# A change to a kernel

A Trainium2 kernel in raw Bass. Each change is traced through the code before it is run; then its result is given, and at the end why.

## The inputs

From the reference program:

~~~python
D_MODEL = 1024
BATCH = 1
SEQ = 512
DEPTH = 1
DEC_BATCH = 8
DEC_SEQ = 4
PAST_LEN = 2048
PAGE_SIZE = 128
EPS = 1e-6
N_MEM = 256
POOL_WINDOWS = (2, 4, 8, 16)
POOL_GROUP = 128
POOL_WIDTH = POOL_GROUP * len(POOL_WINDOWS)
POOL_HIST = max(POOL_WINDOWS) - 1
MLA_HEADS = 8
Q_LORA = 384
KV_LORA = 256
QK_NOPE = 64
QK_ROPE = 32
V_HEAD = 64
ROPE_BASE = 10000.0
ATTN_BLOCK = 128
X_HEADS = 4
X_HEAD_DIM = 128
X_WIDTH = X_HEADS * X_HEAD_DIM
N_BRANCH = 3
SPLITS = (POOL_WIDTH, Q_LORA, KV_LORA, QK_ROPE, X_WIDTH)
IN_WIDTH = sum(SPLITS) + N_BRANCH * D_MODEL
PEER_HEADS = 8
N_KEYS = 128
N_EXPERTS = N_KEYS * N_KEYS
PEER_QDIM = 256
PEER_HALF = PEER_QDIM // 2
PEER_TOPK = 16
PEER_CHUNK = 128
kernel_name = 'pool_mla_memory_peer_hybrid_step'
~~~

The reference program's inputs, by name, type and shape:

~~~text
x_prompt: float32 [1, 512, 1024]
x_sample: float32 [8, 4, 1024]
cache_kv_latent: float32 [1, 160, 128, 256]
cache_k_rope: float32 [1, 160, 128, 32]
state_pool: float32 [1, 8, 15, 512]
cache_mem_k: float32 [1, 8, 256, 4, 128]
cache_mem_v: float32 [1, 8, 256, 4, 128]
page_table: int32 [8, 16]
mem_prompt: float32 [1, 256, 1024]
attn_norm: float32 [1, 1024]
w_in: float32 [1, 1024, 4768]
q_norm: float32 [1, 384]
kv_norm: float32 [1, 256]
w_q_up: float32 [1, 384, 8, 96]
w_uk: float32 [1, 256, 8, 64]
w_uv: float32 [1, 256, 8, 64]
w_pool_grp: float32 [1, 4, 128, 128]
pool_scale: float32 [1, 512]
mem_norm: float32 [1, 1024]
w_mem_k: float32 [1, 1024, 4, 128]
w_mem_v: float32 [1, 1024, 4, 128]
w_pool_out: float32 [1, 512, 1024]
w_mla_out: float32 [1, 512, 1024]
w_x_out: float32 [1, 512, 1024]
w_o: float32 [1, 1024, 1024]
ffn_norm: float32 [1, 1024]
w_peer_q: float32 [1, 1024, 8, 256]
peer_k1: float32 [1, 128, 128]
peer_k2: float32 [1, 128, 128]
peer_u: float32 [1, 16384, 1024]
peer_v: float32 [1, 16384, 1024]
final_norm: float32 [1024]
~~~

## The kernel

This version passes the check below. Parts that the changes do not touch are left out, as marked.

~~~python
from contextlib import ExitStack
import concourse.bass as bass
from concourse import mybir
from concourse.bass import DynSlice, IndirectOffsetOnAxis
ALU = mybir.AluOpType
ACT = mybir.ActivationFunctionType
F32 = mybir.dt.float32
U32 = mybir.dt.uint32
AX_X = mybir.AxisListType.X
P = 128
D = 1024
DK = D // P
EPS = 1e-6
NS = 32
# ... lines 15 to 19 left out
TILES = 1 + SEQ // P
# ... lines 21 to 32 left out
EH, NKEY, TOPK = 8, 128, 16
RING = 14
QUADS = P // 4
QJ = 2 * EH
# ... lines 37 to 51 left out
def stream_units():
    for j, (what, c, w) in enumerate(STREAM):
# ... lines 54 to 56 left out
        elif what in ("u", "qx"):
# ... lines 58 to 91 left out
def hybrid_step(nc, x_prompt, x_sample, cache_lat, cache_kr, state_pool, cache_mk, cache_mv, page_table,
# ... lines 93 to 96 left out
    with ExitStack() as ctx:
        sem = lambda name: ctx.enter_context(nc.semaphore(name))
        ARENA = 207 * 1024
        arena = ctx.enter_context(nc.sbuf_tensor("arena", [P, ARENA // 4], F32))
        bank = ctx.enter_context(nc.psum_tensor("bank", [P, 8, 512], F32))
# ... lines 102 to 167 left out
        psum_b = at(167, [SEQ + HIST])
        ssum_a = at(169.25, [NB, HIST + TS])
        ssum_b = at(170, [NB, HIST + TS])
        pages = at(115.75, [2 * 4, PGRP, LATW])
        wukT = at(45.5, [H, KL])
        qrot = at(52, [NB, H, TS])
        qlat = at(56, [2, NB, H, TS])
        latT = at(164, [2, 2, 512])
        krpT = at(172, [2, 512])
        scor = at(176, [2080])
        prob = at(184.25, [2080])
        probT = at(60, [17, NS])
        olat = at(203.5, [KL])
        olatT = at(54, [2, H, NB, TS])
        osmp = at(58, [512])
        smem = at(115.75, [4, 2, 2, 512])
        smT = at(147.75, [XH, MEM])
        sms = at(151.75, [XH, MEM])
        smpT = at(155.75, [XH, 2, TS])
        smo = at(156, [512])
        kT = at(170, [H, SEQ])
        vtm = at(158, [4, 512])
        mkT = at(166, [XH, MEM])
        prb = at(142, [3, 512])
        prbT = at(148, [2, 4, P])
        otm = at(152, [2, 512])
        wmg = at(62.5, [2, 3, 12, P])
        mgT = at(98.5, [DK, NT])
        sig = at(115.5, [2, 2, HALF])
        mtmp = at(119.75, [2, HALF])
        wo = at(122, [DK, D])
        hall = at(167, [TILES, D])
        hn = at(187, [TILES, D])
        hnT = at(20, [DK, NT])
        wpq = [at(37, [DK, P]), at(41, [DK, P]), at(6, [DK, P])]
        qp = at(45, [2, NT])
        keysT = at(49.25, [2, P])
        keys = at(50.25, [2, P])
        ring = [at(61 + 4 * i, [D]) for i in range(8)] + [at(133 + 4 * i, [D]) for i in range(RING - 8)]
        zw = at(93, [P, NS])
        sc_0 = at(157, [QJ, NKEY])
# ... lines 209 to 214 stand in the diff
        gates = at(4.75, [2, P])
        act_a = at(18, [2, P])
        act_g = at(2, [P])
        wts = at(2.5, [P])
        blockT = at(3.0, [NS])
        cand = at(56.5, [2, 256])
        onehot = at(58.5, [32, 16])
        val = at(51.25, [4, 16])
        vix = at(51.5, [4, 16], U32)
        vixf = at(51.75, [4, 16])
        top, top0 = at(52.0, [2, 16]), at(52.125, [2, 16])
        sel = at(52.25, [2, 16], U32)
        sela = at(52.375, [2, 16], U32)
        selb = at(52.5, [2, 16], U32)
        selaf = at(52.625, [2, 16])
        selbf = at(52.75, [2, 16])
        e1 = at(52.875, [2, 16])
        e2 = at(53.0, [2, 16])
        gexp = at(53.125, [2, 16])
        gs2 = at(53.25, [8])
        gr2 = at(53.375, [8])
        ld_const, ld_gain, ld_w, ld_state = sem("ld_const"), sem("ld_gain"), sem("ld_w"), sem("ld_state")
        zeroed = sem("zeroed")
        ld_x = [sem(f"ld_x{i}") for i in range(3)]
        sqrt_done, xs_done, xT_mm, xT_ev = map(sem, ("sqrt_done", "xs_done", "xT_mm", "xT_ev"))
        ld_ring = [sem(f"ld_ring{i}") for i in range(WRING)]
        st_mm, st_ev = sem("st_mm"), sem("st_ev")
        rstd_read, q_sqrt, q_norm_done, kr_done, c_mm, c_ev_d, c_ev_a = map(
            sem, ("rstd_read", "q_sqrt", "q_norm_done", "kr_done", "c_mm", "c_ev_d", "c_ev_a"))
        qu_mm, qu_ev, qu_rope, qt_mm, qt_ev = map(sem, ("qu_mm", "qu_ev", "qu_rope", "qt_mm", "qt_ev"))
        hi_mm, hi_ev, uo_mm, uo_ev, pool_d, pool_mm, pool_ev = map(
            sem, ("hi_mm", "hi_ev", "uo_mm", "uo_ev", "pool_d", "pool_mm", "pool_ev"))
        ld_pool = sem("ld_pool")
        uk_mm, uk_ev, ql_mm, ql_ev = map(sem, ("uk_mm", "uk_ev", "ql_mm", "ql_ev"))
        ld_page = [sem(f"ld_page{i}") for i in range(8)]
        pt_mm, pt_ev, pt_ed, ps_mm, ps_ev, ps_max, ps_exp, pp_mm, pp_ev, pv_free, pv_mm, pv_ev, po_mm, po_ev = map(
            sem, ("pt_mm", "pt_ev", "pt_ed", "ps_mm", "ps_ev", "ps_max", "ps_exp", "pp_mm", "pp_ev", "pv_free",
                  "pv_mm", "pv_ev", "po_mm", "po_ev"))
        so_mm, so_ev, sot_mm, sot_ev = map(sem, ("so_mm", "so_ev", "sot_mm", "sot_ev"))
        ld_sm0 = 16 * PGRP * NB // 2
        (mt_mm, mt_ev, ms_mm, ms_max, ms_exp, mp_mm, mp_ev, mo_mm, mo_ev, mx_mm, mx_ev) = map(
            sem, ("mt_mm", "mt_ev", "ms_mm", "ms_max", "ms_exp", "mp_mm", "mp_ev", "mo_mm", "mo_ev",
                  "mx_mm", "mx_ev"))
        kv_mm, kv_ev, krk_done = sem("kv_mm"), sem("kv_ev"), sem("krk_done")
        (at_mm, at_max, at_exp, at_tm, at_te, at_pv, at_oe, at_xm, at_xe) = map(
            sem, ("at_mm", "at_max", "at_exp", "at_tm", "at_te", "at_pv", "at_oe", "at_xm", "at_xe"))
        ld_mg = [sem(f"ld_mg{i}") for i in range(2)]
        mg_mm, mg_sig, mg_ev = sem("mg_mm"), sem("mg_sig"), sem("mg_ev")
        ld_wo, wo_mm, wo_ev = sem("ld_wo"), sem("wo_mm"), sem("wo_ev")
        hn_rep, h_sqrt, h_norm, hT_mm, hT_ev = map(sem, ("hn_rep", "h_sqrt", "h_norm", "hT_mm", "hT_ev"))
        ld_keys, key_mm, key_ev = sem("ld_keys"), sem("key_mm"), sem("key_ev")
        ld_pq = [sem(f"ld_pq{i}") for i in range(3)]
        pq_mm, pq_ev, sc_mm, sc_ev = map(sem, ("pq_mm", "pq_ev", "sc_mm", "sc_ev"))
        land = [sem(f"land{i}") for i in range(RING)]
        land0 = [16 * PGRP * NB // 2 if i < 8 else 0 for i in range(RING)]
        (tk_gap, tk_exp, id_next, idt_mm, idt_ev, gelu_done, w_done, wt_mm, z_zero, z_done, u_free, v_free,
         acc_free, hs_zero, ld_hs) = map(sem, (
# ... lines 272 to 277 stand in the diff
        block = ctx.enter_context(nc.Block())
        @block.sync
        def _(sp):
            n_store = 0
            def store(dst, src):
                nonlocal n_store
                n_store += 1
                sp.dma_start(dst, src).then_inc(stored, 16)
            def load_x(i):
                if i >= 3:
                    sp.wait_ge(xT_mm, 2 * (i - 2))
                dst = xin[:, i % 3]
                if i == 0:
                    sp.dma_start(dst[0:NS], x_sample.rearrange("b t d -> (b t) d")).then_inc(ld_x[0], 16)
                elif i < TILES:
                    sp.dma_start(dst, x_prompt[0, (i - 1) * P:i * P]).then_inc(ld_x[i % 3], 16)
                else:
                    m = i - TILES
                    sp.dma_start(dst, mem_prompt[0, m * P:(m + 1) * P]).then_inc(ld_x[i % 3], 16)
            def load_stream(j):
                what, c, w = STREAM[j]
                if j >= WRING:
                    last = max(n for n, u in enumerate(UNITS) if u[0] == j - WRING)
                    sp.wait_ge(st_mm, last + 1)
                if what in ("qkv", "u", "qx"):
                    c += {"qkv": OFF_CQ, "u": OFF_U, "qx": OFF_QX}[what]
                    src = w_in[0][:, c:c + w]
                else:
                    src = (w_mem_k if what == "mk" else w_mem_v)[0].rearrange("d h e -> d (h e)")[:, c:c + w]
                sp.dma_start(wring[:, j % WRING, :, 0:w], src.rearrange("(k p) n -> p k n", p=P)).then_inc(
                    ld_ring[j % WRING], 16)
            sp.dma_start(ident[:], c_ident.rearrange("a p n -> p a n")).then_inc(ld_const, 16)
            sp.dma_start(gattn[:], attn_norm[0].rearrange("(k p) -> p k", p=P), allow_slow_non_contiguous=True).then_inc(ld_const, 16)
            sp.dma_start(gmem[:], mem_norm[0].rearrange("(k p) -> p k", p=P), allow_slow_non_contiguous=True).then_inc(ld_const, 16)
            for i in range(3):
                load_x(i)
            load_stream(0)
            load_stream(1)
            for i in range(3, 7):
                load_x(i)
# ... lines 318 to 399 left out
            for i in range(2 * QJ):
                if i >= 3:
                    sp.wait_ge(pq_mm, i - 2)
                sp.dma_start(wpq[i % 3], wq[:, :, i % QJ]).then_inc(ld_pq[i % 3], 16)
            sp.wait_ge(pq_mm, 2 * QJ)
            sp.dma_start(gfin[:], final_norm.rearrange("(a d) -> a d", a=1).to_broadcast([P, D])).then_inc(ld_gain, 16)
            sp.wait_ge(hs_zero, 1)
            sp.wait_ge(wo_ev, 2 * TILES)
            for j in range(4):
                sp.dma_start(hs[32 * j:32 * j + 8], hall[8 * j:8 * j + 8, TILES - 1]).then_inc(ld_hs, 16)
            for p in range(TILES - 1):
                sp.wait_ge(f_out, p + 1)
                sp.dma_start(y_p[0, p * P:(p + 1) * P], hn[:, p]).then_inc(st_y, 16)
            sp.wait_ge(f_out, TILES)
            ys = y_s.rearrange("b t d -> (b t) d")
            for j in range(4):
                sp.dma_start(ys[8 * j:8 * j + 8], hn[32 * j:32 * j + 8, TILES - 1]).then_inc(st_y, 16)
# ... lines 417 to 421 left out
        def _(pool):
# ... lines 423 to 440 left out
            def gather(s, table, ix):
                pool.indirect_dma_start(out=ring[s % RING], out_offset=None, in_=table[0],
                                        in_offset=IndirectOffsetOnAxis(ap=ix, axis=0)).then_inc(land[s % RING], 16)
            for s, (kind, p, n) in enumerate(ORDER):
                if s == 8:
                    pool.wait_ge(wo_ev, 2 * TILES)
                    pool.memset(zw[:], 0.0).then_inc(z_zero, 1)
                if s >= RING:
                    was, pp, pn = ORDER[s - RING]
# ... lines 450 to 463 left out
        def _(pe):
# ... lines 465 to 482 left out
            def stream(n):
# ... lines 484 to 493 left out
                elif what in ("u", "qx"):
# ... lines 495 to 719 left out
            def prompt_kv(n):
# ... lines 721 to 726 left out
                elif n < 10:
# ... lines 728 to 820 left out
            def resid(i):
                t = (i + 1) % TILES
                for c in range(2):
                    n = 2 * i + c
                    if n >= 4:
                        pe.wait_ge(wo_ev, n - 3)
                    sum_k(bank[0:rows(t), n % 4], lambda k: mgT[:, k, cols(t)],
                          lambda k: wo[:, k, c * 512:(c + 1) * 512], DK).then_inc(wo_mm, 1)
            def turn_h(i):
                r = rows((i + 1) % TILES)
                pe.wait_ge(h_norm, i + 1)
            def turn_h(i):
                r = rows((i + 1) % TILES)
                pe.wait_ge(h_norm, i + 1)
                for c in range(2):
# ... lines 836 to 838 left out
                    for k in range(4):
                        last = turn(bank[:, 4 + n % 2, k * P:k * P + r], hn[0:r, i, (4 * c + k) * P:(4 * c + k + 1) * P], r)
                    last.then_inc(hT_mm, 1)
            def first_queries(q):
# ... lines 843 to 845 left out
                for a in range(4):
                    j = 4 * q + a
                    pe.wait_ge(ld_pq[j % 3], 16 * (j // 3 + 1))
                    sum_k(bank[:, 6, a * P:(a + 1) * P], lambda k: wpq[j % 3][:, k], lambda k: hnT[:, k, pcols(0)],
                          DK).then_inc(pq_mm, 1)
# ... lines 851 to 870 left out
            first_queries(1)
            resid(3)
            first_scores(1)
            turn_h(2)
            first_queries(2)
            resid(4)
            first_scores(2)
            turn_h(3)
            turn_h(4)
            first_queries(3)
            first_scores(3)
            def queries(j):
                i = QJ + j
                pe.wait_ge(ld_pq[i % 3], 16 * (i // 3 + 1))
                pe.wait_ge(pq_ev, 4 + max(j - 1, 0))
                sum_k(bank[:, 4 + j % 2, 0:REST], lambda k: wpq[i % 3][:, k], lambda k: hnT[:, k, P:NT],
                      DK).then_inc(pq_mm, 1)
            def key_scores(j):
                pe.wait_ge(pq_ev, 4 + j + 1)
                pe.wait_ge(sc_ev, 4 + j)
                for t in range(3):
                    pe.matmul(bank[:, 6, t * P:(t + 1) * P], qp[:, j % 2, t * P:(t + 1) * P], keysT[:, j % 2],
                              start=True, stop=True)
                pe.matmul(bank[0:NS, 7, 0:P], qp[:, j % 2, 3 * P:REST], keysT[:, j % 2], start=True,
                          stop=True).then_inc(sc_mm, 1)
            pe.wait_ge(hT_ev, 2 * TILES)
            for j in range(QJ + 1):
                if j < QJ:
                    queries(j)
                if j >= 1:
                    key_scores(j - 1)
            def turn_ids(p):
                pe.wait_ge(id_next, 4 * p + 4)
                if p >= 1:
                    pe.wait_ge(idt_ev, p)
                turn(bank[:, 4, 0:P], idF[:, p % 2], P).then_inc(idt_mm, 1)
            def turn_weights(p):
                pe.wait_ge(w_done, p + 1)
                if p >= 1:
                    pe.wait_ge(z_done, p)
# ... lines 911 to 918 stand in the diff
                    for s in at_slot:
# ... lines 920 to 926 stand in the diff
            turn_ids(0)
            pe.wait_ge(wo_ev, 2 * TILES)
            for p in range(TILES):
                if p < TILES - 1:
                    if p >= 1:
                        turn_ids(p)
                    turn_weights(p)
                weigh(p)
        @block.scalar
        def _(act):
            chain = 0
            def link(ins):
                nonlocal chain
                chain += 1
                ins.then_inc(act_chain, 1)
                act.wait_ge(act_chain, chain)
            def copy(dst, src, scale=1.0):
                return act.activation(dst, src, ACT.Copy, scale=scale)
            def root_mean(r, col, src, width):
                link(act.activation(junk[0:r, 0:width], src, ACT.Square, accum_out=ss[0:r, col:col + 1]))
                return act.activation(std[0:r, col:col + 1], ss[0:r, col:col + 1], ACT.Sqrt, scale=1.0 / width,
                                      bias=eps[0:r])
            act.wait_ge(zeroed, 5)
            def squares(i):
                act.wait_ge(ld_x[i % 3], 16 * (i // 3 + 1))
                r = NS if i == 0 else P
                root_mean(r, i, xin[0:r, i % 3], D).then_inc(sqrt_done, 1)
            def stream_out(n):
                j, what, c, w, m = UNITS[n]
                act.wait_ge(st_mm, n + 1)
                b = 4 + n % 4
                if what == "qkv":
                    last = copy(cqkv[0:rows(m), m, c:c + w], bank[0:rows(m), b, 0:w])
                elif what == "qx":
                    last = copy(qxT[:, c, m * HALF:(m + 1) * HALF], bank[:, b, 0:HALF])
                elif what == "u":
                    if m == 0:
                        copy(uS[:, c, :, HIST:HIST + TS], bank[:, b, 0:NS].rearrange("p (b t) -> p b t", t=TS))
                        copy(unew[:, c], bank[:, b, 0:NS])
                        last = copy(uP[:, c, HIST:HIST + HALF - NS], bank[:, b, NS:HALF])
                    else:
                        last = copy(uP[:, c, HIST + HALF - NS:HIST + SEQ], bank[:, b, 0:HALF])
                else:
                    last = copy(mkv[:, 0 if what == "mk" else 1, m, c:c + w], bank[:, b, 0:w])
# ... lines 971 to 987 left out
            def out_c(t):
# ... lines 989 to 991 left out
                copy(cT[:, :, cols(t)], bank[:, b, 0:2 * P].rearrange("p (k r) -> p k r", k=2)[:, :, 0:r])
                copy(krT[NOPE:QD, cols(t)], bank[NOPE:QD, b, 2 * P:2 * P + r]).then_inc(c_ev_a, 1)
# ... lines 994 to 999 left out
            for t in range(TILES + 1):
                if t < TILES:
# ... lines 1002 to 1004 left out
                    for c in range(2):
                        n = 2 * t + c
                        act.wait_ge(qu_mm, n + 1)
                        copy(qtm[0:r, t % 2, c * 384:(c + 1) * 384], bank[0:r, 4 + n % 4, 0:384]).then_inc(qu_ev, 1)
                if t >= 1:
                    r = rows(t - 1)
                    for c in range(2):
                        n = 2 * (t - 1) + c
                        act.wait_ge(qt_mm, n + 1)
                        copy(qT[0:QD, 4 * c:4 * c + 4, cols(t - 1)],
                             bank[0:QD, n % 4].rearrange("p (k r) -> p k r", k=4)[:, :, 0:r]).then_inc(qt_ev, 1)
            act.wait_ge(hi_mm, 1)
            for g in range(PG):
                last = copy(uS[:, g, :, 0:HIST], bank[:, 0, g * P:g * P + NB * HIST].rearrange("p (b t) -> p b t", b=NB))
            last.then_inc(hi_ev, 1)
            for n in range(4):
                act.wait_ge(uk_mm, n + 1)
                copy(wukT[0:NOPE, 2 * n:2 * n + 2].rearrange("p a b -> p (a b)"), bank[0:NOPE, n]).then_inc(uk_ev, 1)
            act.wait_ge(ql_mm, 1)
            for c in range(2):
                src = bank[:, 4].rearrange("p (h c b t) -> p c b h t", h=H, c=2, b=NB)[:, c]
                copy(qlat[:, c], src).then_inc(ql_ev, 1)
# ... lines 1027 to 1030 left out
            def turn_out(n):
# ... lines 1032 to 1034 left out
                copy(latT[:, n % 2, 0], bank[:, 0]).then_inc(pt_ev, 1)
            def score_out(b, g):
# ... lines 1037 to 1039 left out
                copy(scor[0:NS, g * 512:g * 512 + w], bank[0:NS, 3 + m % 2, 0:w]).then_inc(ps_ev, 1)
# ... lines 1041 to 1063 left out
            copy(moT[:, :, 0:NS], bank[:, 4, 0:4 * NS].rearrange("p (c n) -> p c n", c=4)).then_inc(sot_ev, 1)
            def mem_keys_out(b):
                if b >= 1:
                    act.wait_ge(ms_mm, b)
                for i in range(2):
                    act.wait_ge(mt_mm, 2 * b + i + 1)
                    copy(smT[:, 2 * i:2 * i + 2].rearrange("p a b -> p (a b)"), bank[:, i]).then_inc(mt_ev, 1)
            def prompt_kv_out(n):
# ... lines 1072 to 1074 left out
                elif n < 10:
# ... lines 1076 to 1078 left out
                copy(dst, bank[0:r, 4]).then_inc(kv_ev, 1)
            mem_keys_out(0)
            for b in range(NB + 2):
# ... lines 1082 to 1095 left out
                if b >= 2:
                    act.wait_ge(mx_mm, b - 1)
                    copy(xoT[:, :, (b - 2) * TS:(b - 1) * TS], bank[:, 7, 0:4 * TS].rearrange("p (c n) -> p c n", c=4)).then_inc(
                        mx_ev, 1)
            for u in range(len(ATT) + 6):
# ... lines 1101 to 1108 left out
                if 2 <= u <= len(ATT) + 1:
# ... lines 1110 to 1113 left out
                    copy(prbT[:, u % 2, 0:L // P].rearrange("p a b -> p (a b)"),
                         bank[:, 3 + u % 2, 0:L]).then_inc(at_te, 1)
                for g, (kind, q, _, end) in enumerate(GROUPS):
                    if u - 5 == end:
                        act.wait_ge(at_xm, g + 1)
                        dst = moT if kind == "mla" else xoT
                        copy(dst[:, :, cols(q + 1)], bank[:, 7].rearrange("p (c n) -> p c n", c=4)).then_inc(at_xe, 1)
            for n in range(3 * DK):
                act.wait_ge(mg_mm, n + 1)
                if n >= 2:
                    act.wait_ge(mg_ev, n - 1)
                b = 4 * (n % 2)
                act.activation(sig[:, n % 2], bank[:, b:b + 2, 0:HALF], ACT.Sigmoid).then_inc(mg_sig, 1)
            def resid_mean(i):
                t = (i + 1) % TILES
                act.wait_ge(wo_ev, 2 * (i + 1))
                if i >= 1:
                    act.wait_ge(h_norm, i)
                root_mean(rows(t), 0, hall[0:rows(t), i], D).then_inc(h_sqrt, 1)
            def turn_h_out(i):
                r = rows((i + 1) % TILES)
                for c in range(2):
                    n = 2 * i + c
                    act.wait_ge(hT_mm, n + 1)
                    copy(hnT[:, 4 * c:4 * c + 4, pcols(i)],
                         bank[:, 4 + n % 2].rearrange("p (k r) -> p k r", k=4)[:, :, 0:r]).then_inc(hT_ev, 1)
            def first_queries_out(q):
                act.wait_ge(pq_mm, 4 * (q + 1))
                if q >= 2:
                    act.wait_ge(sc_mm, q - 1)
                copy(qp[:, q % 2, 0:4 * P], bank[:, 6]).then_inc(pq_ev, 1)
            def first_scores_out(q):
                act.wait_ge(sc_mm, q + 1)
                copy(sc_0[:, 4 * q:4 * q + 4].rearrange("p a b -> p (a b)"), bank[:, 7]).then_inc(sc_ev, 1)
            def query_out(j):
                act.wait_ge(pq_mm, QJ + j + 1)
                act.wait_ge(sc_mm, 4 + j - 1)
                copy(qp[:, j % 2, 0:REST], bank[:, 4 + j % 2, 0:REST]).then_inc(pq_ev, 1)
            def scores_out(j):
                act.wait_ge(sc_mm, 4 + j + 1)
                q = j // 4
                copy(sc_r[:, :, j], bank[:, 6, 0:3 * P].rearrange("p (t k) -> p t k", k=P))
                copy(sc_s[32 * q:32 * q + 32, j % 4], bank[0:NS, 7, 0:P]).then_inc(sc_ev, 1)
            def picked_exp(n):
                act.wait_ge(tk_gap, n + 1)
                act.activation(gexp[:], top[:], ACT.Exp).then_inc(tk_exp, 1)
            def gelu(p):
                w = P if p < TILES - 1 else NS
                act.wait_ge(u_free, u_count(p, w - 1))
# ... lines 1163 to 1168 stand in the diff
                    act.wait_ge(z_zero, 1)
                else:
                    act.wait_ge(v_free, QUADS * p)
                w = 32 if p < TILES - 1 else 8
                dst = zw.rearrange("p (j i) c -> p j (i c)", j=4)[:, :, 0:33 * w - 32:33]
                src = bank[:, 5, 0:P] if p < TILES - 1 else blockT[:]
                copy(dst, src.rearrange("p (j i) -> p j i", j=4)).then_inc(z_done, 1)
            def final_mean(p):
                act.wait_ge(acc_free, p + 1)
                if p >= 1:
                    act.wait_ge(f_out, p)
                src = hall[:, p] if p < TILES - 1 else hs[:]
                root_mean(P, 0, src, D).then_inc(f_sqrt, 1)
            resid_mean(0)
            act.wait_ge(key_mm, 1)
            copy(keysT.rearrange("p a b -> p (a b)"), bank[:, 7, 0:2 * P]).then_inc(key_ev, 1)
            turn_h_out(0)
            first_queries_out(0)
            resid_mean(1)
            first_scores_out(0)
            resid_mean(2)
            turn_h_out(1)
            first_queries_out(1)
            picked_exp(0)
            resid_mean(3)
            first_scores_out(1)
            turn_h_out(2)
# ... lines 1196 to 1201 stand in the diff
            first_scores_out(3)
            picked_exp(1)
            for j in range(QJ + 1):
                if j < QJ:
                    query_out(j)
                if j >= 1:
                    scores_out(j - 1)
# ... lines 1209 to 1229 stand in the diff
            def link(ins):
                nonlocal chain
                chain += 1
                ins.then_inc(dve_chain, 1)
                dve.wait_ge(dve_chain, chain)
            tt, ts, stt = dve.tensor_tensor, dve.tensor_scalar, dve.scalar_tensor_tensor
            dve.wait_ge(zeroed, 5)
            dve.wait_ge(ld_const, 48)
            def scale_x(i):
                r = NS if i == 0 else P
                dve.wait_ge(sqrt_done, i + 1)
                link(dve.reciprocal(rstd[0:r, i:i + 1], std[0:r, i:i + 1]))
                ts(xin[0:r, i % 3], xin[0:r, i % 3], rstd[0:r, i:i + 1], None, ALU.mult).then_inc(xs_done, 1)
            def out_x(i):
                r = NS if i == 0 else P
                for c in range(2):
                    n = 2 * i + c
                    dve.wait_ge(xT_mm, n + 1)
                    src = bank[:, n % 4].rearrange("p (k r) -> p k r", k=4)[:, :, 0:r]
                    g = (gattn if i < TILES else gmem)[:, 4 * c:4 * c + 4].unsqueeze(2).to_broadcast([P, 4, r])
                    dst = xnT[:, 4 * c:4 * c + 4, cols(i)] if i < TILES else \
                        mnT[:, 4 * c:4 * c + 4, (i - TILES) * P:(i - TILES + 1) * P]
                    tt(dst, src, g, ALU.mult).then_inc(xT_ev, 1)
            for i in range(8):
                if i < 7:
                    scale_x(i)
                if i >= 1:
                    out_x(i - 1)
            dve.wait_ge(ld_gain, 16 * 10)
            for t in range(TILES):
                r = rows(t)
                dve.wait_ge(q_sqrt, 2 * t + 1)
                dve.reciprocal(rstd[0:r, 0:1], std[0:r, 0:1]).then_inc(rstd_read, 1)
                dve.wait_ge(rstd_read, 2 * t + 1)
                ts(cqkv[0:r, t, 0:QL], cqkv[0:r, t, 0:QL], rstd[0:r, 0:1], None, ALU.mult).then_inc(q_norm_done, 1)
                dve.wait_ge(q_sqrt, 2 * t + 2)
                dve.reciprocal(rstd[0:r, 1:2], std[0:r, 0:1]).then_inc(rstd_read, 1)
                dve.wait_ge(rstd_read, 2 * t + 2)
                stt(cqkv[0:r, t, QL:QL + KL], cqkv[0:r, t, QL:QL + KL], rstd[0:r, 1:2], gkv[0:r], ALU.mult,
                    ALU.mult).then_inc(q_norm_done, 1)
            def rope(dst, src, cos, sin, ta, tb):
                half = ROPE // 2
                x1, x2 = src[..., 0:half], src[..., half:ROPE]
                tt(ta[..., 0:half], x1, cos, ALU.mult)
                tt(ta[..., half:ROPE], x2, cos, ALU.mult)
                tt(tb[..., 0:half], x2, sin, ALU.mult)
                link(tt(tb[..., half:ROPE], x1, sin, ALU.mult))
                tt(dst[..., 0:half], ta[..., 0:half], tb[..., 0:half], ALU.subtract)
                return tt(dst[..., half:ROPE], ta[..., half:ROPE], tb[..., half:ROPE], ALU.add)
            rope(krp[:, :, NOPE:QD], cqkv[:, :, QL + KL:QL + KL + ROPE], trig[:, :, 0:16], trig[:, :, 16:32],
                 rot_a[:, 0:TILES], rot_b[:, 0:TILES]).then_inc(kr_done, 1)
            for t in range(TILES):
# ... lines 1282 to 1284 left out
                tt(qnT[:, :, cols(t)], src, gq.unsqueeze(2).to_broadcast([P, 3, r]), ALU.mult).then_inc(c_ev_d, 1)
# ... lines 1286 to 1300 left out
            for g in range(PG):
# ... lines 1302 to 1305 left out
                for step in range(g + 1):
# ... lines 1307 to 1309 left out
                    tt(dP[:, lo:n], sP[:, lo:n], sP[:, lo - sh:n - sh], ALU.add)
                    link(tt(dS[:, :, lo:], sS[:, :, lo:], sS[:, :, lo - sh:HIST + TS - sh], ALU.add))
                    sP, sS = dP, dS
                link(tt(sP[:, HIST:HIST + 16], sP[:, HIST:HIST + 16], cntfix[:, g], ALU.mult))
                stt(dT[:, g, NS:NT], sP[:, HIST:n], 1.0 / w, uP[:, g, HIST:n], ALU.mult, ALU.subtract)
                stt(dT[:, g, 0:NS].rearrange("p (b t) -> p b t", b=NB), sS[:, :, HIST:], 1.0 / w,
                    uS[:, g, :, HIST:], ALU.mult, ALU.subtract).then_inc(pool_d, 1)
# ... lines 1317 to 1326 left out
            def largest(b):
                dve.wait_ge(ps_ev, 5 * (b + 1))
                new = scor[0:NS, PAGES * PAGE:PAGES * PAGE + NS]
                link(tt(new, new, smask[0:NS, b], ALU.add))
                link(dve.reduce_max(smx0[0:NS, b:b + 1], scor[0:NS], AX_X))
                ts(smx[0:NS, b:b + 1], smx0[0:NS, b:b + 1], -MLA_SCALE, None, ALU.mult).then_inc(ps_max, 1)
            for b in range(NB + 1):
# ... lines 1334 to 1350 left out
                if b >= 1:
                    link(dve.reciprocal(srec[0:NS, a:a + 1], ssum[0:NS, a:a + 1]))
                    dve.wait_ge(pv_mm, a + 1)
                    ts(olat[0:NS], bank[0:NS, 7, 0:KL], srec[0:NS, a:a + 1], None, ALU.mult).then_inc(pv_ev, 1)
# ... lines 1355 to 1360 left out
            for b in range(NB + 1):
                if b < NB:
# ... lines 1363 to 1366 left out
                    ts(mmx[0:TS], mmx0[0:TS], -MEM_SCALE, None, ALU.mult).then_inc(ms_max, 1)
                if b >= 1:
# ... lines 1369 to 1379 left out
                    tt(smo[0:TS].rearrange("p (h e) -> p h e", h=XH), bank[0:TS, 6].rearrange("p (h e) -> p h e", h=XH),
                       mrec[0:TS].unsqueeze(2).to_broadcast([TS, XH, XD]), ALU.mult).then_inc(mo_ev, 1)
            for u in range(len(ATT) + 4):
                if u < len(ATT):
                    kind, q, h, L = ATT[u]
                    dve.wait_ge(at_mm, u + 1)
                    if kind == "mla":
                        d = bank[:, u % 3, L - P:L]
                        link(tt(d, d, causal[:], ALU.add))
                    link(dve.reduce_max(nmax0[:, u:u + 1], bank[:, u % 3, 0:L], AX_X))
                    ts(nmax[:, u:u + 1], nmax0[:, u:u + 1], -(MLA_SCALE if kind == "mla" else MEM_SCALE), None,
                       ALU.mult).then_inc(at_max, 1)
                for g, (kind, q, first, end) in enumerate(GROUPS):
                    if u - 4 == end:
# ... lines 1394 to 1399 left out
                        tt(otm[:, g % 2].rearrange("p (h e) -> p h e", h=n),
                           bank[:, 5 + g % 2].rearrange("p (h e) -> p h e", h=n),
                           rinv[:, first:end + 1].unsqueeze(2).to_broadcast([P, n, 512 // n]), ALU.mult).then_inc(at_oe, 1)
            for n in range(3 * DK):
# ... lines 1404 to 1407 left out
                if i == 0:
                    if f == 0:
                        dve.wait_ge(st_lat, 16 * 4)
                    tt(out, sig[:, n % 2], bank[:, b:b + 2, 0:HALF], ALU.mult).then_inc(mg_ev, 1)
                    dve.wait_ge(mg_ev, n + 1)
                else:
                    link(tt(mtmp[:], sig[:, n % 2], bank[:, b:b + 2, 0:HALF], ALU.mult))
                    tt(out, out, mtmp[:], ALU.add).then_inc(mg_ev, 1)
# ... lines 1416 to 1419 left out
            def resid(i):
                r = rows((i + 1) % TILES)
                for c in range(2):
# ... lines 1423 to 1425 left out
                    tt(part, part, bank[0:r, n % 4], ALU.add).then_inc(wo_ev, 1)
                dve.wait_ge(h_sqrt, i + 1)
                link(dve.reciprocal(rstd[0:r, i:i + 1], std[0:r, 0:1]))
                stt(hn[0:r, i], hall[0:r, i], rstd[0:r, i:i + 1], gffn[0:r], ALU.mult, ALU.mult).then_inc(h_norm, 1)
# ... lines 1430 to 1437 left out
            def pick_sides(n):
# ... lines 1439 to 1441 left out
                    src = sc_0[:, 4 * q:4 * q + 4]
                elif p < TILES - 1:
                    dve.wait_ge(sc_ev, 4 + 4 * q + 4)
                    src = sc_r[:, p - 1, 4 * q:4 * q + 4]
                else:
                    dve.wait_ge(sc_ev, 4 + QJ)
                    src = sc_s
                for a in range(4):
                    top16(val[:, a], vix[:, a], src[:, a])
                step(dve.tensor_copy(vixf[:], vix[:]))
            def pick_pairs(n):
                p, q = n // 4, n % 4
                for h in range(2):
                    step(tt(cand[:, h].rearrange("p (a b) -> p a b", a=16), val[:, 2 * h].unsqueeze(2).to_broadcast([P, 16, 16]),
                            val[:, 2 * h + 1].unsqueeze(1).to_broadcast([P, 16, 16]), ALU.add))
                for h in range(2):
                    top16(top0[:, h], sel[:, h], cand[:, h])
                tt(top[:], top0[:], top0[:, :, 0:1].to_broadcast([P, 2, 16]), ALU.subtract).then_inc(tk_gap, 1)
                ts(sela[:], sel[:], 4, None, ALU.logical_shift_right)
                step(ts(selb[:], sel[:], 15, None, ALU.bitwise_and))
                dve.tensor_copy(selaf[:], sela[:])
                step(dve.tensor_copy(selbf[:], selb[:]))
                for side, pos, dst in ((0, selaf, e1), (1, selbf, e2)):
                    step(tt(onehot[:], pos.rearrange("p a b -> p (a b)").unsqueeze(2).to_broadcast([P, 32, 16]),
                            iota16.unsqueeze(1).to_broadcast([P, 32, 16]), ALU.is_equal))
                    for h in range(2):
                        part = onehot[:, 16 * h:16 * h + 16]
                        last = tt(part, part, vixf[:, 2 * h + side].unsqueeze(1).to_broadcast([P, 16, 16]), ALU.mult)
                    step(last)
                    step(dve.reduce_sum(dst.rearrange("p a b -> p (a b)"), onehot[:], AX_X))
                mine = slice(32 * q, 32 * q + 32)
                stt(idF[:, p % 2, mine].rearrange("p (a b) -> p a b", a=2), e1[:], float(NKEY), e2[:], ALU.mult, ALU.add)
                stt(idU[:, p % 2, mine].rearrange("p (a b) -> p a b", a=2), e1[:], float(NKEY), e2[:], ALU.mult,
                    ALU.add).then_inc(id_next, 1)
                dve.wait_ge(tk_exp, n + 1)
                step(dve.reduce_sum(gs2[:, 0:2], gexp[:], AX_X))
                step(dve.reciprocal(gr2[:, 0:2], gs2[:, 0:2]))
                step(tt(gates[:, p % 2, mine].rearrange("p (a b) -> p a b", a=2), gexp[:],
                        gr2[:, 0:2].unsqueeze(2).to_broadcast([P, 2, 16]), ALU.mult))
            def pick(n):
# ... lines 1482 to 1491 stand in the diff
                    dve.wait_ge(idt_mm, p + 1)
                    dve.tensor_copy(idT[:, p % 2], bank[:, 4, 0:P]).then_inc(idt_ev, 1)
                else:
                    step(dve.transpose(blockT[:], idF[:, p % 2, 0:NS]))
                    dve.tensor_copy(idT[:, p % 2, 0:NS], blockT[:]).then_inc(idt_ev, 1)
            def weights(p):
                w = P if p < TILES - 1 else NS
                dve.wait_ge(gelu_done, p + 1)
                if p >= 1:
                    dve.wait_ge(wt_mm, p)
                mine = tt(wts[:, 0:w], act_g[:, 0:w], gates[:, p % 2, 0:w], ALU.mult)
                if p < TILES - 1:
                    mine.then_inc(w_done, 1)
                else:
                    step(mine)
                    dve.transpose(blockT[:], wts[:, 0:NS]).then_inc(wt_mm, 1)
            def add_sum(p):
                dve.wait_ge(v_free, QUADS * (p + 1) if p < TILES - 1 else QUADS * p + NS // 4)
# ... lines 1510 to 1516 stand in the diff
                    dve.wait_ge(ld_gain, 16 * 11)
                y = hall[:, p] if p < TILES - 1 else hs
                link(dve.reciprocal(rstd[:, 8 + p:9 + p], std[:, 0:1]))
                stt(hn[:, p], y, rstd[:, 8 + p:9 + p], gfin[:], ALU.mult, ALU.mult).then_inc(f_out, 1)
            resid(0)
            resid(1)
            pick_sides(0)
            resid(2)
            pick_pairs(0)
            resid(3)
            resid(4)
            dve.wait_ge(h_norm, TILES)
            for q in range(1, 4):
# ... lines 1530 to 1571 stand in the diff
        "page_table", "mem_prompt", "attn_norm", "w_in", "q_norm", "kv_norm", "w_q_up", "w_uk", "w_uv",
        "w_pool_grp", "pool_scale", "mem_norm", "w_mem_k", "w_mem_v", "w_pool_out", "w_mla_out", "w_x_out",
        "w_o", "ffn_norm", "w_peer_q", "peer_k1", "peer_k2", "peer_u", "peer_v", "final_norm"]
_OUTS = [(1, SEQ, D), (NB, TS, D), (1, 1, SEQ, KL), (1, 1, SEQ, ROPE), (1, 1, HIST, 512),
         (1, 1, MEM, XH, XD), (1, 1, MEM, XH, XD), (1, NB, TS, KL), (1, NB, TS, ROPE), (1, NB, HIST, 512)]
def shape_constants():
    import numpy as np
    f = np.float32
    p = np.arange(P)
    fold = ((p[:, None] % NS == p[None, :]) & (p[None, :] < NS)).astype(f)
    ident = np.stack([np.eye(P, dtype=f), fold])
    causal = np.where(p[None, :] <= p[:, None], 0.0, -1.0e30).astype(f)
    row_t, col = np.arange(NS) % TS, np.arange(NS)
    smask = np.full((NS, NB, NS), -1.0e30, f)
    for b in range(NB):
        own = (col[None, :] // TS == b) & (col[None, :] % TS <= row_t[:, None])
        smask[:, b][own] = 0.0
    inv = np.power(f(10000.0), -np.arange(16, dtype=f) / f(16)).astype(f)
    pos = np.zeros((TILES, P), f)
    pos[0, :NS] = 2048 + np.arange(NS) % TS
    pos[1:] = np.arange(SEQ).reshape(TILES - 1, P)
    ang = (pos[:, :, None] * inv).astype(f)
    trig = np.ascontiguousarray(np.concatenate([np.cos(ang), np.sin(ang)], -1).astype(f).transpose(1, 0, 2))
    w = np.array([2, 4, 8, 16], f)[:, None]
    cnt = np.broadcast_to((w / np.minimum(np.arange(16, dtype=f) + 1, w)).astype(f), (P, PG, 16)).copy()
    iota = np.broadcast_to(np.arange(16, dtype=f), (P, 16)).copy()
    return {"c_ident": ident, "c_causal": causal, "c_smask": smask, "c_trig": trig,
            "c_cnt": cnt, "c_iota": iota}
def kernel(**inputs):
    import numpy as _np
    import concourse.bacc as _bacc
    from concourse import mybir as _mybir
    from concourse.bass_utils import run_bass_kernel_spmd as _run
    nc = _bacc.Bacc("TRN2", target_bir_lowering=False, num_devices=1)
    arrays, args = {}, []
    for name in _INS:
        a = _np.ascontiguousarray(inputs[name])
        arrays[f"in_{name}_dram"] = a
        args.append(nc.dram_tensor(f"in_{name}_dram", a.shape, _mybir.dt.from_np(a.dtype), kind="ExternalInput").ap())
    for name, a in shape_constants().items():
        arrays[f"in_{name}_dram"] = a
# ... lines 1613 to 1618 left out
~~~

## The check

Each version is built for the chip and then run in the instruction-level simulator with its race detector on. The run must end, and the outputs must be finite and agree with the reference within bounds. A version can fail by a data race, a semaphore race, a deadlock, NaN or inf, wrong values, a read of memory that it has not written, or a refusal by the build. The simulator fills memory that was never written with NaN and refuses most reads of bytes that still belong to an earlier tile.

## Change 1, to the kernel above

~~~diff
--- before.py
+++ after.py
@@ -209,6 +209,7 @@
         sc_r = at(109, [3, QJ, NKEY])
         sc_s = at(165, [4, NKEY])
         hs = at(20, [D])
+        h_dot = bank[:, 2:4].rearrange("p a b -> p (a b)")
         idU = at(1, [2, P], U32)
         idF = at(54.5, [2, P])
         idT = at(55.5, [2, P], U32)
@@ -272,6 +273,7 @@
             "tk_gap", "tk_exp", "id_next", "idt_mm", "idt_ev", "gelu_done", "w_done", "wt_mm", "z_zero", "z_done",
             "u_free", "v_free", "acc_free", "hs_zero", "ld_hs"))
         f_sqrt, f_out = sem("f_sqrt"), sem("f_out")
+        h_in = sem("h_in")
         st_y = sem("st_y")
         stored, st_lat, st_pool = sem("stored"), sem("st_lat"), sem("st_pool")
         dve_chain, act_chain = sem("dve_chain"), sem("act_chain")
@@ -911,8 +913,8 @@
                 turn(bank[:, 5, 0:P], wts[:], P).then_inc(wt_mm, 1)
             def weigh(p):
                 pe.wait_ge(z_done, p + 1)
-                if p >= 2:
-                    pe.wait_ge(acc_free, p - 1)
+                if p >= 1:
+                    pe.wait_ge(acc_free, p)
                 quads = QUADS if p < TILES - 1 else NS // 4
                 for i in range(quads):
                     at_slot = [PLACE["v", p, 4 * i + j] for j in range(4)]
@@ -920,7 +922,7 @@
                         pe.wait_ge(land[s % RING], land0[s % RING] + 16 * (s // RING + 1))
                     for c in range(2):
                         for j in range(4):
-                            last = pe.matmul(bank[32 * j:32 * j + 32, 2 * (p % 2) + c], zw[:, 32 * j + i],
+                            last = pe.matmul(bank[32 * j:32 * j + 32, c], zw[:, 32 * j + i],
                                              ring[at_slot[j] % RING][:, c * 512:(c + 1) * 512],
                                              start=(i == 0), stop=(i == quads - 1))
                     last.then_inc(v_free, 1)
@@ -1163,6 +1165,13 @@
                 if p >= 1:
                     act.wait_ge(w_done, p)
                 act.activation(act_g[:, 0:w], act_a[:, p % 2, 0:w], ACT.Gelu).then_inc(gelu_done, 1)
+            def load_h(p):
+                if p == 0:
+                    act.wait_ge(wo_ev, 8)
+                    act.wait_ge(h_norm, 1)
+                elif p == TILES - 1:
+                    act.wait_ge(hn_rep, 1)
+                copy(h_dot, hn[:, p]).then_inc(h_in, 1)
             def spread(p):
                 act.wait_ge(wt_mm, p + 1)
                 if p == 0:
@@ -1196,6 +1205,7 @@
             first_queries_out(2)
             resid_mean(4)
             first_scores_out(2)
+            load_h(0)
             turn_h_out(3)
             turn_h_out(4)
             first_queries_out(3)
@@ -1209,21 +1219,15 @@
                 if j == 8:
                     picked_exp(2)
             picked_exp(3)
-            picked_exp(4)
-            gelu(0)
-            spread(0)
-            for p in range(1, TILES - 1):
-                for q in range(4):
-                    picked_exp(4 * p + q + 1)
-                    if p >= 2 and q == 0:
-                        final_mean(p - 2)
+            for p in range(TILES):
                 gelu(p)
+                if p < TILES - 1:
+                    load_h(p + 1)
                 spread(p)
-            final_mean(TILES - 3)
-            gelu(TILES - 1)
-            spread(TILES - 1)
-            final_mean(TILES - 2)
-            final_mean(TILES - 1)
+                if p < TILES - 1:
+                    for n in range(4 * p + 4, min(4 * p + 8, 4 * TILES - 3)):
+                        picked_exp(n)
+                final_mean(p)
         @block.vector
         def _(dve):
             chain = 0
@@ -1482,10 +1486,12 @@
                 pick_sides(n)
                 pick_pairs(n)
             def products(p, k0, k1):
+                if k0 == 0:
+                    dve.wait_ge(h_in, p + 1)
                 for k in range(k0, k1):
                     s = PLACE["u", p, k]
                     dve.wait_ge(land[s % RING], land0[s % RING] + 16 * (s // RING + 1))
-                    dve.tensor_tensor_reduce(ring[s % RING], ring[s % RING], hn[:, p], 1.0, 0.0, ALU.mult, ALU.add,
+                    dve.tensor_tensor_reduce(ring[s % RING], ring[s % RING], h_dot, 1.0, 0.0, ALU.mult, ALU.add,
                                              act_a[:, p % 2, k:k + 1]).then_inc(u_free, 1)
             def ids_out(p):
                 if p < TILES - 1:
@@ -1510,7 +1516,7 @@
                 if p == TILES - 1:
                     dve.wait_ge(ld_hs, 64)
                 y = hall[:, p] if p < TILES - 1 else hs
-                tt(y, y, bank[:, 2 * (p % 2):2 * (p % 2) + 2].rearrange("p a b -> p (a b)"), ALU.add).then_inc(acc_free, 1)
+                tt(y, y, bank[:, 0:2].rearrange("p a b -> p (a b)"), ALU.add).then_inc(acc_free, 1)
             def final_out(p):
                 dve.wait_ge(f_sqrt, p + 1)
                 if p == 0:
@@ -1530,42 +1536,29 @@
                 last = dve.tensor_copy(hn[32 * q:32 * q + 32, slot(0)], hn[0:32, slot(0)])
             last.then_inc(hn_rep, 1)
             dve.wait_ge(hn_rep, 1)
-            for p in range(TILES - 1):
-                for q in range(4):
-                    pick(4 * p + q + 1)
-                    if p == 0 and q == 3:
-                        products(0, 96, 108)
-                        ids_out(0)
-                        products(0, 108, P)
-                    elif p >= 1 and p < TILES - 1 and q == 2:
-                        products(p, 64, 92)
-                        products(p, 92, 96)
-                    elif p >= 1 and q == 3:
-                        products(p, 96, 104)
-                        ids_out(p)
-                        products(p, 104, P)
-                    elif p >= 2 and q == 0:
-                        products(p, 0, 8)
-                        add_sum(p - 2)
-                        products(p, 8, 24)
-                        final_out(p - 2)
-                        products(p, 24, 32)
-                    else:
-                        products(p, 32 * q, 32 * q + 32)
+            for q in range(4):
+                if q >= 1:
+                    pick(q)
+                if q == 3:
+                    products(0, 96, 108)
+                    ids_out(0)
+                    products(0, 108, P)
+                else:
+                    products(0, 32 * q, 32 * q + 32)
+            weights(0)
+            dve.wait_ge(pq_mm, 2 * QJ)
+            dve.memset(hs[:], 1.0).then_inc(hs_zero, 1)
+            for p in range(1, TILES):
+                w = P if p < TILES - 1 else NS
+                for n in range(4 * p, min(4 * p + 4, 4 * TILES - 3)):
+                    pick(n)
+                add_sum(p - 1)
+                products(p, 0, 8)
+                ids_out(p)
+                products(p, 8, 24)
+                final_out(p - 1)
+                products(p, 24, w)
                 weights(p)
-                if p == 0:
-                    dve.wait_ge(pq_mm, 2 * QJ)
-                    dve.memset(hs[:], 1.0).then_inc(hs_zero, 1)
-            products(TILES - 1, 0, 8)
-            add_sum(TILES - 3)
-            products(TILES - 1, 8, 20)
-            ids_out(TILES - 1)
-            products(TILES - 1, 20, 24)
-            final_out(TILES - 3)
-            products(TILES - 1, 24, NS)
-            weights(TILES - 1)
-            add_sum(TILES - 2)
-            final_out(TILES - 2)
             add_sum(TILES - 1)
             final_out(TILES - 1)
 _INS = ["x_prompt", "x_sample", "cache_kv_latent", "cache_k_rope", "state_pool", "cache_mem_k", "cache_mem_v",
~~~

### Trace

1. Hunks in order.
 - `h_dot` names PSUM banks 2 and 3 as [P, 1024] fp32.
 - The semaphore `h_in` is added.
 - `weigh(p)` waits `acc_free >= p` from p = 1 and always writes banks 0 and 1, where it used `2 * (p % 2) + c`.
 - ACT gains `load_h(p)`, which copies `hn[:, p]` to `h_dot`. `load_h(0)` is called after `first_scores_out(2)`.
 - The ACT tail becomes one loop of gelu, load_h(p+1), spread, picked_exp and final_mean.
 - `products` waits on `h_in` when k0 is 0 and reads `h_dot`.
 - `add_sum` reads banks 0 and 1.
 - The DVE tail is reordered: picks of tile p, add_sum(p-1), products(p), with ids_out(p) and final_out(p-1) among them, then weights(p).

2. Operand legality. `copy(h_dot, hn[:, p])` is an fp32 ACT write of 4 KiB per partition in PSUM, which ScalarE may make. `tensor_tensor_reduce(ring, ring, h_dot, ...)` has one SBUF and one PSUM tensor input. The Trainium skill's PSUM page allows VectorE at most one PSUM tensor input, and that is what is used. Shapes are [P, 1024] on both sides.

3. Are banks 2 and 3 free at `load_h(0)`? PE `resid` writes `bank[.., n % 4]` for n = 0..9, so banks 2 and 3 are last written at n = 6, 7. DVE evacuates them with `tt(part, part, bank[0:r, n % 4], ALU.add).then_inc(wo_ev, 1)`, so `wo_ev` = 8 follows the read of n = 7. `act.wait_ge(wo_ev, 8)` covers that; n = 8, 9 use banks 0 and 1. Later PE work goes to banks 4 to 7 (turn_h, queries, scores, ids, weights) and to 0 and 1 (weigh). Nothing else enters 2 and 3.

4. Is `hn[:, p]` written before each load? `load_h(0)` waits `h_norm` 1. `load_h(1..3)` has no wait of its own, but ACT earlier passed `resid_mean(4)`, with `act.wait_ge(h_norm, i)` at i = 4, so columns 0..3 are complete. Column 4 needs the replication, and `act.wait_ge(hn_rep, 1)` stands for it.

5. Can `load_h(p+1)` overwrite `h_dot` under `products(p)`? It follows `gelu(p)`, which opens with `act.wait_ge(u_free, u_count(p, w - 1))`, the last product of tile p. In the other direction, products(p) waits `h_in >= p + 1`: load_h(0) gives 1 and load_h(4) gives 5, with ACT the only incrementer. Each trip is ordered both ways, and ACT and DVE do not meet in banks 2 and 3.

6. The accumulator is now single. weigh(0) follows `pe.wait_ge(wo_ev, 2 * TILES)`, so banks 0 and 1 are evacuated. weigh(1) waits acc_free 1, from add_sum(0); weigh(4) waits 4, from add_sum(3). add_sum(p) waits v_free 32(p+1), or 128 + 8 = 136 for the last tile. PE writes and DVE reads cannot overlap. `start=(i == 0)` stays per column strip and bank.

7. Pick counts. DVE does pick 0 early, then 1, 2, 3 in the q loop, then 4..7, 8..11, 12..15 and `range(16, 17)`. ACT does 0, 1, 2, 3 before the loop, then 4..7 at p = 0 through 16 at p = 3 and none at p = 4. They match, 17 each.

8. Is there a wait cycle between ACT and DVE? At p = 0, gelu(0) waits on products(0); weights(0) waits gelu_done 1. ACT then does load_h(1) with no new wait. spread(0) waits wt_mm 1 from PE. picked_exp 4..7 serves DVE's picks 4..7, which come before add_sum(0). add_sum(0) needs weigh(0), which needs z_done 1, already given. final_mean(0) waits acc_free 1; final_out(0) waits f_sqrt 1 and stands after products(1, 8..24), which needs h_in 2, already given.
 Middle, p = 2: ids_out(2) waits idt_mm 3. PE reaches turn_ids(2) after weigh(1), which add_sum(1) has already required; id_next 12 comes from the picks before.
 Last: ids_out(4) transposes on DVE; weights(4) brings wt_mm to 5 and spread(4) takes v_free 128. final_mean(4) and final_out(4) close. No cycle appears among these engines.

9. Waits removed with the old blocks. final_out(p-1) overwrites `hn[:, p-1]`, which load_h(p-1) reads; f_sqrt p comes from ACT after that load. `std` is rewritten by final_mean(p) behind f_out p; for p = 0, acc_free 1 puts it after DVE's resid reads. `idT[:, p % 2]` is rewritten by ids_out(p) after add_sum(p-1), so the gathers of v(p-2) are consumed. `gexp` is rewritten only after tk_gap n+1, which DVE issues after its earlier reads.

10. Can Pool's ring stall? It has 14 slots, and a gather into a used slot waits for its former holder. DVE now demands all of v(p-1) in add_sum(p-1) before consuming any u(p). With ORDER as u(0), v(0), u(1), v(1), at most 14 u(p) gathers run ahead, and all of v(p-1) lies before them, so this moves. With ORDER mixing v(p-1) and u(p) one for one, the ring would fill with unconsumed u(p) and hang. The lines that build ORDER are left out, so this is not decided. The older deferral of add_sum to p-2 hints at mixing; the new order, with picks batched before add_sum(p-1), fits a sequential one.

11. Would u(p) gathers lack indices? In the sequential case u(p) waits for id_next, given by picks 4p.. ahead of add_sum(p-1). Those picks need nothing from Pool beyond tile p-1's products, so DVE is not held.

12. Weighing. Every printed access is ordered. The riskiest new one is the ACT rewrite of `h_dot` under the products, closed by `act.wait_ge(u_free, u_count(p, w - 1))` and `dve.wait_ge(h_in, p + 1)`. The one remaining danger is a hang through the unseen gather order. No printed line establishes it, so a pass is forecast, with deadlock the clear alternative.

Verdict before the run: it passes the check (chance of passing: 59 in 100).

### Result

The version passed the check. It also gave the right result on a Trainium2 chip.

## Why change 1 passed

A near version deadlocked:

~~~text
DeadlockException: Deadlock detected!
simulate(): machine quiescent with 14 timeline(s) still parked — deadlock:
  Core 0: DVE waits for ACT, ACT waits for DVE.
  Core 0: DVE is stuck at I-16739 (TensorTensor, kernel.py:1509): gelu_done (Sem233) is 0 and must be >= 1. ACT I-14925 (Activation, kernel.py:1167) would add 1, but comes 2 instructions after I-14923, where ACT is stuck; 4 more instructions would add to it.
  Core 0: ACT is stuck at I-14923 (Activation, kernel.py:1161): tk_gap (Sem228) is 4 and must be >= 5. DVE I-16809 (TensorTensor, kern
~~~

From that version to this one:

~~~diff
--- before.py
+++ after.py
@@ -1220,5 +1220,4 @@
                     picked_exp(2)
             picked_exp(3)
-            picked_exp(4)
             for p in range(TILES):
                 gelu(p)
~~~

It could most easily have broken at the order of `picked_exp` on ACT against `pick` and `weights` on DVE. `picked_exp(n)` opens with `act.wait_ge(tk_gap, n + 1)`, and DVE raises `tk_gap` once per pick. After the change DVE does picks 0 to 3, then `weights(0)`, and pick 4 only at p = 1. So ACT may take only `picked_exp(0)` to `picked_exp(3)` before `gelu(0)`; `for n in range(4 * p + 4, min(4 * p + 8, 4 * TILES - 3))` then gives 4 to 7 after `spread(0)`, and so on to 16.

The near version kept `picked_exp(4)` ahead of the loop. Its message shows ACT stuck with `tk_gap` 4, needing 5, while DVE is stuck at a TensorTensor with `gelu_done` 0, needing 1. That is the multiply in `weights(0)`, behind `dve.wait_ge(gelu_done, p + 1)`. The fifth `tk_gap` comes from pick 4, after `weights(0)`; the first `gelu_done` comes from `gelu(0)`, after `picked_exp(4)`. Without that line `gelu(0)` is reached.

The deciding rule comes from the code and the message: each engine's queue must place a wait after whatever its partner needs to satisfy it. The `h_dot` accesses are separately ordered by `h_in` and `u_free`. The chip run also gave the right result.

The trace in hindsight. Step 7, with step 8, decided it: 4 picks and 4 exponentials before `gelu(0)`, 17 of each in all. Step 8 checked the right pair of engines but did not single out that an exponential too early would lock them.

Step 9 says "`gexp` is rewritten only after tk_gap n+1, which DVE issues after its earlier reads"; that is true of the printed `pick_pairs` order for the batched picks, so it stands. 

Step 10 rested on the left-out lines that build ORDER, and step 11 assumed a sequential case; the pass settles the hang doubt for the simulator, and the chip's right result shows that its run ended. Step 9's gather claim for `idT` follows from the printed `land` and `v_free` waits; the index that each gather takes stands in left-out lines, as do the lines that build ORDER.

To carry over. When a change reorders work on two engines that signal each other, count for each wait how many increments the partner has issued before its own next wait on this engine, especially for calls hoisted ahead of a loop.
